# A change to a kernel

A Trainium2 kernel in raw Bass. Each change is traced through the code before it is run; then its result is given, and at the end why.

## The inputs

From the reference program:

~~~python
D_MODEL = 1024
BATCH = 1
SEQ = 512
DEPTH = 2
HEAD_DIM = 64
ROPE_DIMS = HEAD_DIM // 4
ROPE_THETA = 500000.0
Q_BLOCK = 128
CONV_W = 3
CONV_WIDTH = 512
DIFF_HEADS = 4
DIFF_V_DIM = 2 * HEAD_DIM
NSA_HEADS = 8
NSA_GROUPS = 2
NSA_HPG = NSA_HEADS // NSA_GROUPS
CMP_BLOCK = 32
CMP_STRIDE = 16
SEL_BLOCK = 64
SEL_TOPK = 16
N_LOCAL_SEL = 2
WINDOW = 512
PHI_HIDDEN = 128
BRANCH_WIDTH = 512
N_BRANCHES = 3
D_FF = 2816
ALPHA = (2 * DEPTH) ** 0.25
BETA = (8 * DEPTH) ** -0.25
LN_EPS = 1e-5
NEG = -1e30
BIG = 1e30
COL_SIZES = (CONV_WIDTH, CONV_WIDTH, CONV_WIDTH,
             DIFF_HEADS * 2 * HEAD_DIM, DIFF_HEADS * 2 * HEAD_DIM, DIFF_HEADS * DIFF_V_DIM,
             NSA_HEADS * HEAD_DIM, 6 * NSA_GROUPS * HEAD_DIM, N_BRANCHES * NSA_HEADS,
             N_BRANCHES * D_MODEL)
D_IN = sum(COL_SIZES)
SPLIT_POINTS = tuple(int(c) for c in np.cumsum(COL_SIZES)[:-1])
N_MIXERS = 2
N_A_LAYERS = (DEPTH + 1) // 2
N_B_LAYERS = DEPTH // 2
RMS_EPS = 1e-6
def setup_inputs(seed=0):
    out = dict(first_inputs(seed))
    for name, value in second_inputs(seed + 1).items():
        if name != "x":
            out[name + "_2"] = value
    return out
def setup_inputs(seed=0):
    import zlib
    import numpy as np
    out = dict(_drawn_inputs(seed))
    spreads = {}
    factors = {'diff_lambda': 2.957,
     'diff_subln': 6.569,
     'ffn_conv_b': 3.234,
     'a_gate_b_2': 8.0,
     'b_w1_2': 8.0,
     'b_w2_2': 8.0,
     'b_a0_2': 3.055,
     'b_a1_2': 3.023,
     'b_a2_2': 3.154,
     'b_gn_b_2': 8.0,
     'nsa_cmp_pos': 4.416,
     'a_conv_b_2': 3.256,
     'a_b_out_2': 3.48}
    for name, (base, spread) in spreads.items():
        noise = np.random.default_rng([zlib.crc32(name.encode()), seed]).standard_normal(out[name].shape)
        drawn = base * np.exp(spread * noise) if base else spread * noise
        out[name] = __import__('jax').numpy.asarray(drawn.astype(out[name].dtype))
    for name, factor in factors.items():
        out[name] = (out[name] * factor).astype(out[name].dtype)
    return out
~~~

## The kernel

This version passes the check below. Parts that the changes do not touch are left out, as marked.

~~~python
import concourse.bass as bass
from concourse import mybir
from concourse.alu_op_type import AluOpType as ALU
from contextlib import ExitStack
import math
import numpy as np
F32 = mybir.dt.float32
F32R = mybir.dt.float32r
ACT = mybir.ActivationFunctionType
AXX = mybir.AxisListType.X
P = 128
S = 512
# ... lines 13 to 56 left out
for _name, _n in (("ident", P), ("rot", P), ("maskneg", P), ("mean", P), ("cmask", ST * NCMP),
# ... lines 58 to 102 left out
NHR = D // HD
P2COL = {}
_at = 0
for _name, _n in (("ln", 2 * 6 * KT), ("mem_norm", KT), ("conv_w", 4 * KT), ("conv_b", KT), ("b_in", 2 * KT),
                  ("gate_b", 2 * KT), ("lam", KT), ("b_out", KT), ("mu", 6 * KT), ("w0", KT), ("a0", KT), ("k_k", KT),
                  ("k_a", KT), ("r_k", KT), ("gn_g", KT), ("gn_b", KT), ("rms_eps", 1), ("gn_eps", 1)):
    P2COL[_name] = (_at, _n)
    _at += _n
NPAR2 = _at
C2COL = {}
_at = 0
for _name, _n in (("mask1", 2 * P), ("mask2", 2 * P), ("upper", SUB), ("lower", SUB), ("reset", S), ("ones", P), ("sel", 2 * NHR - 2)):
    C2COL[_name] = (_at, _n)
    _at += _n
NCST2 = _at
UNITS = [("diff", qi, hp) for qi in range(ST) for hp in range(DH // 2)] + \
        [(b, qi, w) for b in (0, 1) for qi in range(ST) for w in range(HPG // 2)]
NU = len(UNITS)
HEADS_OF = [2 if kind == "diff" else 4 for kind, _, _ in UNITS]
HEADS_BEFORE = [sum(HEADS_OF[:u]) for u in range(NU + 1)]
NHEADS = HEADS_BEFORE[NU]
U_SEL = DH // 2 * ST
U_CS = U_SEL - ST
NGATE = 3 * KT
Y_N = 12 + KT
assert NU == NGATE
B_BR = B_MERGE + NGATE
def build(nc, a, out, stop=None):
    ctx = ExitStack()
    with ctx:
        def sb(name, shape, dt=F32):
            return ctx.enter_context(nc.sbuf_tensor(name, shape, dt))
        def sem(name):
            return ctx.enter_context(nc.semaphore(name))
        ps = ctx.enter_context(nc.psum_tensor("ps", [P, 8, 512], F32))
        def both(name, shape):
            base = -(-nc.sbuf_base // 32) * 32
            whole = sb(name, shape)
            return whole, nc.alloc_sbuf_tensor_at(name + "_r", shape, F32R, offset=base)
        ARENA = 73
        arena_base = -(-nc.sbuf_base // 32) * 32
        sb("arena", [P, ARENA, S])
        def over(name, first, n, dt=F32):
            return nc.alloc_sbuf_tensor_at(name, [P, n, S], dt, offset=arena_base + first * S * 4)[:]
        ring, RL = both("ring", [P, RING, CHUNK])
        RHF, RH = both("rounded", [P, RING, CHUNK])
        X, XL = over("X", 0, KT), over("X_lo", 0, KT, F32R)
        AH = over("source_hi", 8, KT, F32R)
        XH, XHF = AH, AH.bitcast(F32)
        Z = over("Z", 16, 28)
        PROB, PT = Z[:, 0:8, :], Z[:, 8:12, :]
        Y, YL = over("Y", 44, 12), over("Y_lo", 44, 12, F32R)
        SCR = Y[:, 4:12, :]
        YB = over("YB", 56, ST).rearrange("p t (h d) -> p t h d", h=DH)
        YC = over("YC", 60, ST).rearrange("p t (h d) -> p t h d", h=NH)
        DV = over("DV", 64, ST)
        def tiles(*parts):
            return [t[:, i, :] for t in parts for i in range(t.shape[1])]
        SWAP = over("SWAP", 68, 2)
        NB = NG * NCMP
        BLK = SCR[:, 0:4, :].rearrange("p t s -> p (t s)")[:, 0:2 * 2 * 8 * NB].rearrange("p (a h e b) -> p a h e b", a=2, h=2, e=8)
        HB = SCR[0:NB, 6, 0:2 * P].rearrange("p (a h) -> p a h", a=2)
        YH = tiles(over("Y_hi_a", 28, 4, F32R), over("Y_hi", 16, 8, F32R))
        YLs = tiles(over("Y_lo_a", 44, 4, F32R), over("Y_lo_b", 24, 4, F32R), over("Y_lo_c", 36, 4, F32R))
        RS = sb("RS", [P, S])
        G0 = tiles(over("G0_a", 68, 5), over("G0_b", 53, 3))
        GATES = G0 + tiles(over("G1_a", 64, 4), over("G1_b", 32, 4), over("G2_a", 48, 4), over("G2_b", 40, 2), over("G2_c", 52, 1)) + [RS[:]]
        M, ML = G0, tiles(over("M_lo_a", 68, 5, F32R), over("M_lo_b", 53, 3, F32R))
        MR = tiles(over("M_hi", 56, KT, F32R))
        T1 = over("T1", 60, KT)
        FH, FL, FHR = over("F", 16, FT), over("F_lo", 16, FT, F32R), over("F_hi", 16 + FT, FT, F32R)
        FHRF = FHR.bitcast(F32)
        T = over("T", 8, KT)
        N, NL = over("N", 56, KT), over("N_lo", 56, KT, F32R)
        ZL2 = over("Z_lo", 16, 28, F32R)
        HW, HL = over("H", 16, HALF), over("H_lo", 16, HALF, F32R)
        HR = over("H_hi", 16 + HALF, HALF, F32R)
        HRF = HR.bitcast(F32)
        PART = over("PART", 48, KT)
        MEMT, CST2T, RELU = over("MEM", 64, 4), over("CST2", 68, 4), over("RELU", 68, 4)
# ... lines 183 to 189 stand in the diff
        PAR = sb("PAR", [P, NPAR])
        H = sb("PHI", [P, 2, NG, NCMP])
        KCC = sb("KCC", [P, 32])
        VCC = sb("VCC", [32, NG, HD])
        CS = sb("CS", [P, ST, NH, NCMP])
        CM = sb("CM", [P, 4, ST * NH])
        AM = sb("AM", [P, 2, 4, 4])
        LAM = sb("LAM", [P, 2 * HD + 8])
        MS = sb("MS", [P, 2, ST * DH])
        LE = sb("LE", [P, 2, 2, 2, P + 2])
        def cst(name):
            c, n = CCOL[name]
            return CST[:, c:c + n]
        def par(name, i=0, n=None):
            c, m = PCOL[name]
            return PAR[:, c + i:c + (m if n is None else i + n)]
        landed = [sem(f"landed{j}") for j in range(RING)]
        used = sem("used")
        x_in = [sem(f"x_in{h}") for h in range(2)]
        cst_in = sem("cst_in")
        par_in = sem("par_in")
        x_ready = sem("x_ready")
        out_done = sem("out_done")
        zc = sem("zc")
        tokc = sem("tokc")
        gsig = sem("gsig")
        rot = sem("rot")
        rope = sem("rope")
        cmpin = sem("cmpin")
        cmp_step = sem("cmp_step")
        cs_step = sem("cs_step")
        cs_tr = sem("cs_tr")
        cs_pt = sem("cs_pt")
        cs_av = sem("cs_av")
        cs_out = sem("cs_out")
        lam_step = sem("lam_step")
        at_sc = sem("at_sc")
        at_max = sem("at_max")
        at_exp = sem("at_exp")
        at_comb = sem("at_comb")
        at_tr = sem("at_tr")
        at_pta, at_ptd = sem("at_pta"), sem("at_ptd")
        at_av = sem("at_av")
        at_out = sem("at_out")
        yb_step = sem("yb_step")
        ytr = sem("ytr")
        y_hi, y_lo = sem("y_hi"), sem("y_lo")
        const_r = sem("const_r")
        w_hi, w_lo = sem("w_hi"), sem("w_lo")
        sg = sem("sg")
        kv_swap = sem("kv_swap")
        mg = sem("mg")
        x1pre = sem("x1pre")
        x2pre = sem("x2pre")
        x1 = sem("x1")
        up_a = sem("up_a")
        up_c = sem("up_c")
        up_g = sem("up_g")
        up_h = sem("up_h")
        ln = {k: sem(f"ln_{k}") for k in ("dve", "xc", "qadd", "sums", "act", "y", "hi")}
        LN_DVE, LN_FIRST, LN_SUM, LN_VAR = 3, 1, 2, 3
        LN_SHIFT, LN_MEAN, LN_SQMEAN = 1, 2, 3
        LN_ACT, LN_MCOPY, LN_MSQ, LN_STD = KT + 3, KT + 1, KT + 2, KT + 3
        SQ = [T1[:, 4, :], T1[:, 5, :]]
        QSUM, SHIFT, MEAN = T1[:, 6, :], T1[:, 7, :], T1[:, 7, :]
        JUNK = sb("JUNK", [P, 1])
        PAR2 = sb("PAR2", [P, NPAR2])
        LRU = sb("LRU", [P, 4, KT])
        MID = sb("MID", [P, 3, KT, RC])
        YC_ADD = LE[:].rearrange("p a b c t -> p (a b c t)")[:, 0:HPG * HD]
        MN = MEMT.rearrange("p t n -> p (t n)").rearrange("p (k s) -> p k s", k=KT)
        CST2 = CST2T.rearrange("p t n -> p (t n)")
        MK = Z[:, 8:12, :].rearrange("p k s -> p (k s)").rearrange("p (k s) -> p k s", k=KT)
        MV = Z[:, 12:16, :].rearrange("p k s -> p (k s)").rearrange("p (k n) -> p k n", k=2)
        MNH, MNL = [t.rearrange("p t n -> p (t n)").rearrange("p (k s) -> p k s", k=KT) for t in (MEM_HI, MEM_LO)]
        MNHF = MNH.bitcast(F32)
        MP = T[:, 0:4, :].rearrange("p k s -> p (k s)").rearrange("p (u h s) -> p u h s", u=2, h=MH)
        SPARE = RHF[:].rearrange("p j (e s) -> p (j e) s", e=2)
        VSGF = VSG[:].rearrange("p t n -> p (t n)")
        CSF = CS[:].rearrange("p t h n -> p (t h n)")
# ... lines 270 to 317 left out
        GB = sb("GB", [P, KT])
# ... lines 319 to 356 left out
        def _(sp):
# ... lines 358 to 362 left out
            sp.dma_start(CST[:], a["cst"]).then_inc(cst_in, 16)
# ... lines 364 to 374 left out
        def _(pe):
# ... lines 376 to 382 left out
            def tile(t, k):
                return t[k] if isinstance(t, list) else t[:, k, :]
            def w(j, k):
                return ring[:, j, k * P:k * P + P]
            def wh(j, k):
                return RH[:, j, k * P:k * P + P]
            def wl(j, k):
                return RL[:, j, k * P:k * P + P]
            def first_quad(split, bank, hi, lo, ready, base, step=1, banks_free=None, lanes=RING - 1, before=None, skewed=False):
                def step_of(k, j):
                    pe.wait_ge(ready, base + step * (k + 1))
                    if k == 0:
                        pe.wait_ge(w_lo, split + (j + 1))
                        if banks_free is not None:
                            pe.wait_ge(banks_free[0], banks_free[1] + (j + 1))
                    ins = three(ps[:, bank + j, :], wh(j, k), wl(j, k), tile(hi, k), tile(lo, k), k == 0, k == KT - 1)
                    if k == KT - 1:
                        ins.then_inc(used, 1)
                if skewed:
                    for j in range(2):
                        for k in range(2):
                            step_of(k, j)
                    for j in range(2):
                        step_of(2, j)
                    for k in range(3):
                        step_of(k, 2)
                for k in range(3 if skewed else 0, KT):
                    if before is not None and k == before[0]:
                        before[1]()
                    for j in range(lanes):
                        step_of(k, j)
                for j in range(lanes, RING):
                    if banks_free is not None:
                        pe.wait_ge(banks_free[0], banks_free[1] + (j + 1))
                    product(split + j, j, bank + j, hi, lo)
            def product(split, j, bank, hi, lo, mid=None):
                pe.wait_ge(w_lo, split + 1)
                for k in range(KT):
                    if mid is not None and k == KT - 2:
                        mid()
                    ins = three(ps[:, bank, :], wh(j, k), wl(j, k), tile(hi, k), tile(lo, k), k == 0, k == KT - 1)
                ins.then_inc(used, 1)
            def tokens(split, j, part, n):
                pe.wait_ge(w_lo, split + 1)
                for t in range(ST):
                    for e in range(2):
                        k, c = 2 * part + e, slice(t * P, t * P + P)
                        ins = three(ps[:, t, 0:n], XH[:, k, c], XL[:, k, c], RH[:, j, e * 512:e * 512 + n],
                                    RL[:, j, e * 512:e * 512 + n], k == 0, k == KT - 1)
                ins.then_inc(used, 1)
            def shift(l, i):
                pe.wait_ge(ln["dve"], (l * 2 + i) * 3 + LN_FIRST)
                mm(ps[:, 4, :], cst("mean"), X[:, 0, :], start=True, stop=True).then_inc(ln["sums"], 1)
            def sums(l, i):
                at = l * 2 + i
                pe.wait_ge(ln["dve"], at * LN_DVE + LN_SUM)
                mm(ps[:, 4, :], cst("mean"), RS[:], start=True, stop=False)
                pe.wait_ge(ln["qadd"], at * (KT - 3) + KT - 3)
                mm(ps[:, 5, :], cst("mean"), QSUM, start=True, stop=False)
            def sums_of(l, i, n):
                at, last = l * 2 + i, n == KT - 1
                pe.wait_ge(ln["xc"], at * KT + n + 1)
                ins = mm(ps[:, 4, :], cst("mean"), X[:, n, :], start=False, stop=last)
                if last:
                    ins.then_inc(ln["sums"], 1)
                pe.wait_ge(ln["act"], at * LN_ACT + n + 1)
                ins = mm(ps[:, 5, :], cst("mean"), SQ[n % 2], start=False, stop=last)
                if last:
                    ins.then_inc(ln["sums"], 1)
            def scores(l, u):
                kind, qi, which = UNITS[u]
                W = (qi + 1) * P
                if u > 0:
                    pe.wait_ge(at_exp, l * NU + u)
                for m in ((0, 1, 2, 3) if kind == "diff" else (0, 2, 1, 3)):
                    if kind == "diff":
                        h, o = 2 * which + m // 2, (m % 2) * HD
                        q, k = Z[o:o + HD, Z_DQ + h, qi * P:W], Z[o:o + HD, Z_DK + h, 0:W]
                    else:
                        o, r = (m // 2) * HD, 2 * which + m % 2
# ... lines 463 to 469 stand in the diff
                t = HEADS_BEFORE[u] + i
                if i == 0:
                    if kind == "diff":
                        pe.wait_ge(at_comb, l * (NU // 3) + u + 1)
                    else:
                        pe.wait_ge(at_exp, l * NU + u + 1)
                if i >= 2:
                    pe.wait_ge(at_pta, l * 2 * NU + 2 * u + i - 1)
                elif U_CS <= u < U_SEL:
                    pe.wait_ge(cs_pt, l * ST + u - U_CS + 1)
                elif u > U_SEL:
                    pe.wait_ge(at_ptd, l * 2 * (NU - U_SEL) + 2 * (u - 1 - U_SEL) + i + 1)
                elif u > 0:
                    pe.wait_ge(at_pta, l * 2 * NU + 2 * (u - 1) + i + 1)
                m = 2 * i if kind == "diff" else i
                for kb in range(qi + 1):
                    ins = nc.tensor.transpose(ps[:, 4 + t % 2, kb * P:kb * P + P],
                                              PROB[:, (u % 2) * 4 + m, kb * P:kb * P + P], cst("ident"))
                ins.then_inc(at_tr, 1)
            def values(l, u, i):
                kind, qi, which = UNITS[u]
                t = HEADS_BEFORE[u] + i
                if i == 0:
                    if u == 0:
                        pe.wait_ge(cs_step, l * 4 + 2)
                    elif U_CS <= u < U_SEL:
                        pe.wait_ge(cs_out, l * ST + u - U_CS + 1)
                    else:
                        pe.wait_ge(at_out, l * NU + u)
                if i < 2:
                    pe.wait_ge(at_pta, l * 2 * NU + 2 * u + i + 1)
                else:
                    pe.wait_ge(at_ptd, l * 2 * (NU - U_SEL) + 2 * (u - U_SEL) + i - 1)
                for kb in range(qi + 1):
                    if kind == "diff":
                        h = 2 * which + i
                        o, v = ps[:, 6, i * P:i * P + P], DV[:, kb, h * P:h * P + P]
                    else:
                        c = kind * P + (i // 2) * HD
                        o, v = ps[:, 6, i * HD:i * HD + HD], VSG[:, kb, c:c + HD]
                    ins = mm(o, PT[:, t % 4, kb * P:kb * P + P], v, start=(kb == 0), stop=(kb == qi))
                ins.then_inc(at_av, 1)
            for l in range(DEPTH):
                Q = l * (CPL // RING)
                W0 = l * SPL
                first_quad(W0, 0, XH, XL, x_ready, l * 16, 2, (zc, l * C_Z), 2 if l == 0 else RING - 1)
                with pe.Fori(1, Z_DQ // RING) as i:
                    for j in range(RING):
                        pe.wait_ge(zc, l * C_Z + i * RING + (j + 1))
                        product(W0 + i * RING + j, j, j, XH, XL)
                def rotate(r0, r1):
                    for r in range(r0, r1):
                        if r >= 4:
                            pe.wait_ge(rope, l * NR + r - 3)
                        mm(ps[:, 4 + r % 4, :], cst("rot"), Z[:, ROPE_TILES[r], :], start=True, stop=True).then_inc(rot, 1)
                pe.wait_ge(cst_in, 16)
                pe.wait_ge(const_r, 1)
                for q in range(Z_DQ // RING, C_Z // RING):
                    for j in range(RING):
                        pe.wait_ge(zc, l * C_Z + q * RING + (j + 1))
                        product(W0 + q * RING + j, j, j, XH, XL)
                    if q > Z_DQ // RING:
                        rotate((q - 1) * RING - Z_DQ, q * RING - Z_DQ)
                pe.wait_ge(zc, l * C_Z + C_Z + 4)
                for j in range(RING):
                    tokens(W0 + (B_VSG + j), j, j, VSG_N)
                rotate(Z_KC - Z_DQ, NR)
                pe.wait_ge(tokc, l * 8 + 4)
                for j in range(2):
                    tokens(W0 + (B_DV + j), j, j, DH * P)
                pe.wait_ge(rope, l * NR + NR)
                pe.wait_ge(cmpin, l + 1)
                for c in range(C_PHI):
                    kv, j = c // 2, (B_PHI + c) % RING
                    arrived(Q + (B_PHI + c) // RING, j)
                    for e in range(8):
                        ins = mm(ps[0:NB, 4 + kv, 0:P], BLK[:, kv, c % 2, e, :], w(j, e),
                                 start=(c % 2 == 0 and e == 0), stop=(c % 2 == 1 and e == 7))
                    ins.then_inc(used, 1)
                tokens(W0 + n_split(B_DV2), 2, 2, DH * P)
                pe.wait_ge(cmp_step, l * 6 + 2)
                tokens(W0 + n_split(B_DV2 + 1), 3, 3, DH * P)
                for kv in range(2):
                    ins = nc.tensor.transpose(ps[:, 6, kv * NB:kv * NB + NB], HB[:, kv, :], cst("ident")[0:NB, 0:NB])
# ... lines 554 to 569 left out
                def turn_cs(u, qi):
                    pe.wait_ge(cs_step, l * 4 + 4)
                    pe.wait_ge(at_pta, l * 2 * NU + 2 * u)
                    for h in range(NH):
                        ins = nc.tensor.transpose(ps[0:NCMP, 4 + h // 4, (h % 4) * P:(h % 4) * P + P], CS[:, qi, h, :], cst("ident"))
# ... lines 575 to 601 left out
                for c in range(4):
                    for t in range(ST):
                        ins = nc.tensor.transpose(ps[:, c, t * P:t * P + P], YB[:, t, c, :], cst("ident"))
# ... lines 605 to 607 left out
                for c in range(4):
                    for t in range(ST):
                        ins = nc.tensor.transpose(ps[:, 4 + c, t * P:t * P + P],
                                                  YC[:, t, 2 * c:2 * c + 2, :].rearrange("p h d -> p (h d)"), cst("ident"))
# ... lines 612 to 660 left out
            def rms_out(i):
                pe.wait_ge(out_add, OUT_AT[i] * (KT - 2) + KT - 2)
                mm(ps[:, 5, :], cst("mean"), QS, start=True, stop=False)
                pe.wait_ge(rms_sq, i * KT + KT)
                mm(ps[:, 5, :], cst("mean"), SQ2[(KT - 1) % 2], start=False, stop=True).then_inc(rms_var, 1)
            def mem_squares():
                pe.wait_ge(scaled, 4 + KT)
                pe.wait_ge(mem_y, 1)
                mm(ps[:, 5, 0:S2], cst("mean"), MSUM, start=True, stop=True)
                for t in range(2):
                    ins = mm(ps[:, 5, S2 + t:S2 + t + 1], MSUM[:, t * P:t * P + P], cst("mean")[:, 0:1], start=True, stop=True)
# ... lines 672 to 677 left out
            def gemm(first, tiles, hi, lo, free, base, src, bank=0, event=None, before=None, skewed=False, second=None, third=None):
# ... lines 679 to 684 left out
                if event is not None:
                    other = (bank + RING) % 8
                    for j in range(RING):
                        if j == 1:
                            pe.wait_ge(in_add, IN_AT[event] + 1)
                            mm(ps[:, other + 3, :], cst("mean"), SQX[:, 0, :], start=True, stop=True).then_inc(rms_var, 1)
# ... lines 691 to 706 left out
            def tail(l):
# ... lines 708 to 735 left out
                def turned2(qi):
                    pe.wait_ge(m_p, l * ST + qi + 1)
                    for kb in range(2):
                        if 1 <= qi < ST - 1:
                            pe.wait_ge(m_pt, l * 2 * ST + 2 * (qi - 1) + kb + 1)
                        for h in range(MH):
                            ins = nc.tensor.transpose(ps[:, MEM_TURNED[qi] + kb, h * P:h * P + P],
                                                      MP[:, qi % 2, h, kb * P:kb * P + P], cst("ident"))
# ... lines 744 to 806 left out
            for c in range(C_MK):
                if c == 4:
                    for n in range(KT):
                        pe.wait_ge(rms_sq, 7 * KT + n + 1)
                        ins = mm(ps[:, 0, :], cst("mean"), SQX[:, n, :], start=(n == 0), stop=(n == KT - 1))
# ... lines 812 to 923 left out
            def turn_tokens(u):
# ... lines 925 to 928 left out
                for e, src in enumerate((BH, KH)):
                    for n in range(2):
                        ins = nc.tensor.transpose(ps[:, o, (2 * e + n) * P:(2 * e + n) * P + P], src[:, n0 + n, t], cst("ident"))
                ins.then_inc(rw["tr"], 1)
                for n in range(2):
                    ins = nc.tensor.transpose(ps[:, o + 1, n * P:n * P + P], VH[:, n0 + n, t], cst("ident"))
# ... lines 935 to 943 left out
            def key_grams(u):
# ... lines 945 to 952 left out
                for q in range(QU):
                    ins = nc.tensor.transpose(ps[:, o + 2, q * P:q * P + P], X0[:, q, :], cst("ident"))
# ... lines 955 to 1004 left out
            def turn_output(u):
# ... lines 1006 to 1010 left out
                for n in range(2):
                    nc.tensor.transpose(ps[:, bank, n * P:n * P + P], YTOK[:, 2 * n:2 * n + 2, :].rearrange("p q i -> p (q i)"), cst("ident"))
# ... lines 1013 to 1056 left out
        def _(act):
# ... lines 1058 to 1070 left out
            def squared(l, i, n):
                at = l * 2 + i
                if n == KT - 1:
                    av(JUNK[:], cst("eps"), ACT.Sqrt)
# ... lines 1075 to 1078 left out
            def layer_norm(l, i, bias, following):
# ... lines 1080 to 1084 left out
                av(RS[:], QSUM, ACT.Sqrt, bias=cst("eps")).then_inc(s["act"], 1)
# ... lines 1086 to 1116 left out
            for l in range(DEPTH):
# ... lines 1118 to 1153 left out
                def turned(u):
                    W = (UNITS[u][1] + 1) * P
                    for i in range(2):
# ... lines 1157 to 1160 left out
                        av(PT[:, t % 4, 0:W], ps[:, 4 + t % 2, 0:W], ACT.Copy).then_inc(at_pta, 1)
                def exps(u):
                    W = (UNITS[u][1] + 1) * P
# ... lines 1164 to 1166 left out
                    for m in range(4):
                        ins = av(PROB[:, (u % 2) * 4 + m, 0:W], ps[:, m, 0:W], ACT.Exp, bias=AM[:, u % 2, 1, m:m + 1],
# ... lines 1169 to 1177 left out
                for u in range(NU):
# ... lines 1179 to 1193 left out
                    if u == U_SEL + 5:
                        act.wait_ge(yb_step, l * 4 + 2)
                        av(MS[:, 1, :], MS[:, 0, :], ACT.Sqrt, bias=cst("eps"), scale=1.0 / P).then_inc(yb_step, 1)
# ... lines 1197 to 1658 left out
        def _(dve):
# ... lines 1660 to 1704 left out
                dve.drain()
                for n in range(RING):
                    tt(X[:, n, :], X[:, n, :], SHIFT, ALU.subtract).then_inc(s["xc"], 1)
                def squares(n):
                    dve.wait_ge(s["act"], at * LN_ACT + n + 1)
                    tt(QSUM, SQ[0] if n == 1 else QSUM, SQ[n % 2], ALU.add).then_inc(s["qadd"], 1)
                def ahead_of(n):
                    stt(X[:, n, :], xl[:, n, :], ALPHA, SHIFT, ALU.mult, ALU.subtract)
                    dve.drain()
                    stt(X[:, n, :], XHF[:, n, :], ALPHA, X[:, n, :], ALU.mult, ALU.add)
                dve.drain()
                tt(RS[:], X[:, 0, :], X[:, 1, :], ALU.add)
                squares(1)
                ahead_of(RING)
                for n in (2, 3):
                    dve.drain()
                    tt(RS[:], RS[:], X[:, n, :], ALU.add)
                    squares(n)
                for n in range(RING, KT):
                    dve.drain()
                    dve.wait_ge(used, ready + each * (n + 1))
                    tt(X[:, n, :], X[:, n, :], ps[:, n - RING, :], ALU.add).then_inc(s["xc"], 1)
                    if n + 1 < KT:
                        ahead_of(n + 1)
                    if n < KT - 2:
                        dve.drain()
                        ins = tt(RS[:], RS[:], X[:, n, :], ALU.add)
                        if n == KT - 3:
                            ins.then_inc(s["dve"], 1)
                        squares(n)
            def maxima(l, u):
                W = (UNITS[u][1] + 1) * P
                dve.wait_ge(at_sc, l * NU + u + 1)
                v.tensor_reduce(AM[:, u % 2, 0, :], ps[:, 0:4, 0:W], AXX, ALU.max)
                dve.drain()
                ts(AM[:, u % 2, 1, :], AM[:, u % 2, 0, :], -SCALE, None, ALU.mult).then_inc(at_max, 1)
            def factors(l, u):
                kind, qi, which = UNITS[u]
                W = (qi + 1) * P
                dve.wait_ge(at_exp, l * NU + u + 1)
                v.reciprocal(AM[:, u % 2, 3, :], AM[:, u % 2, 2, :])
                dve.drain()
                if kind == "diff":
                    ts(AM[:, u % 2, 3, 1:4:2], AM[:, u % 2, 3, 1:4:2], LAM[:, 2 * HD + 5:2 * HD + 6], None, ALU.mult)
                    dve.drain()
                    for i in range(2):
                        b = (u % 2) * 4 + 2 * i
                        ts(PROB[:, b + 1, 0:W], PROB[:, b + 1, 0:W], AM[:, u % 2, 3, 2 * i + 1:2 * i + 2], None, ALU.mult)
                    dve.drain()
                    for i in range(2):
                        b = (u % 2) * 4 + 2 * i
                        ins = stt(PROB[:, b, 0:W], PROB[:, b, 0:W], AM[:, u % 2, 3, 2 * i:2 * i + 1], PROB[:, b + 1, 0:W], ALU.mult, ALU.add)
                    ins.then_inc(at_comb, 1)
                else:
                    f = AM[:, u % 2, 3, :].rearrange("p (g r) -> p g r", g=NG)
                    tt(f, f, unit_heads(GSIG[:, qi, 1 + kind, :], which), ALU.mult)
            def unit_heads(t, w):
                return t.rearrange("p (g w r) -> p w g r", g=NG, w=HPG // 2)[:, w]
            def turned(l, u):
                W = (UNITS[u][1] + 1) * P
                for i in range(2, HEADS_OF[u]):
                    t = HEADS_BEFORE[u] + i
                    dve.wait_ge(at_tr, l * NHEADS + t + 1)
                    if t >= 4:
                        dve.wait_ge(at_av, l * NHEADS + t - 3)
                    v.tensor_copy(PT[:, t % 4, 0:W], ps[:, 4 + t % 2, 0:W]).then_inc(at_ptd, 1)
            def outputs(l, u):
                kind, qi, which = UNITS[u]
                dve.wait_ge(at_av, l * NHEADS + HEADS_BEFORE[u + 1])
                if kind == "diff":
                    v.tensor_copy(YB[:, qi, 2 * which:2 * which + 2, :],
                                  ps[:, 6, 0:2 * P].rearrange("p (h d) -> p h d", h=2)).then_inc(at_out, 1)
                else:
                    o = YC_ADD.rearrange("p (h d) -> p h d", h=HPG)
                    tt(o, ps[:, 6, 0:HPG * HD].rearrange("p (h d) -> p h d", h=HPG),
                       AM[:, u % 2, 3, :].unsqueeze(2).to_broadcast([P, HPG, HD]), ALU.mult)
                    dve.drain()
                    y = YC[:, qi].rearrange("p (g w r) d -> p w g (r d)", g=NG, w=HPG // 2)[:, which]
                    tt(y, y, YC_ADD.rearrange("p (g e) -> p g e", g=NG), ALU.add).then_inc(at_out, 1)
            for n in range(KT):
# ... lines 1785 to 1792 stand in the diff
                lam4 = par("lam").rearrange("p (a b d) -> p a b d", a=2, b=2)
                tt(LAM[:, 0:2 * HD].rearrange("p (a d) -> p a d", a=2), lam4[:, :, 0, :], lam4[:, :, 1, :], ALU.mult)
                dve.drain()
                v.tensor_reduce(LAM[:, 2 * HD:2 * HD + 2], LAM[:, 0:2 * HD].rearrange("p (a d) -> p a d", a=2), AXX, ALU.add).then_inc(lam_step, 1)
                ts(LAM[:, 2 * HD + 6:2 * HD + 7], par("subln"), par("lam_keep"), None, ALU.mult)
                dve.wait_ge(zc, l * C_Z + 4 + Z_DQ)
                for c in range(4):
                    tt(SCR[:, 4 + c, :], Z[:, Z_AC + c, :], Z[:, Z_AV + c, :], ALU.mult)
                dve.drain()
                for c in range(4):
                    ts(Y[:, c, :], SCR[:, 4 + c, :], par("conv_a", 8 + c, 1), None, ALU.mult)
                for k in (1, 0):
                    dve.drain()
                    for c in range(4):
                        y = Y[:, c, 2 - k:S]
                        stt(y, SCR[:, 4 + c, 0:S - 2 + k], par("conv_a", 4 * k + c, 1), y, ALU.mult, ALU.add)
                dve.drain()
                for c in range(4):
                    tt(Y[:, c, :], Y[:, c, :], Z[:, Z_AB + c, :], ALU.mult)
                dve.drain()
                for r, t in enumerate(ROPE_TILES):
                    dve.wait_ge(rot, l * NR + r + 1)
                    tt(SCR[:, 4 + r % 2, :], ps[:, 4 + r % 4, :], cst("sin"), ALU.mult)
                    tt(Z[:, t, :], Z[:, t, :], cst("cos"), ALU.mult)
                    dve.drain()
                    tt(Z[:, t, :], Z[:, t, :], SCR[:, 4 + r % 2, :], ALU.add).then_inc(rope, 1)
                dve.wait_ge(kv_swap, l * 32 + 32)
                for kv in range(2):
                    for half in range(2):
                        p0 = PCOL["pos"][0] + kv * CMP_BLOCK + half * CMP_STRIDE
                        for g in range(NG):
                            for odd in range(2):
                                r = slice(odd * HD, odd * HD + HD)
                                src = Z[r, Z_KC + kv, :] if g == odd else SWAP[r, kv, :]
                                src = src.rearrange("p (n e two) -> p n e two", e=8, two=2)[:, half:half + NCMP, :, odd]
                                pos = PAR[r, p0 + odd:p0 + CMP_STRIDE:2].unsqueeze(1).to_broadcast([HD, NCMP, 8])
                                ins = tt(BLK[r, kv, half, :, g * NCMP:g * NCMP + NCMP].rearrange("p e n -> p n e"), src, pos, ALU.add)
                ins.then_inc(cmpin, 1)
                dve.wait_ge(cmp_step, l * 6 + 3)
                v.tensor_copy(H[:], ps[:, 6, 0:2 * NB].rearrange("p (a g n) -> p a g n", a=2, g=NG)).then_inc(cmp_step, 1)
                dve.wait_ge(cmp_step, l * 6 + 5)
                for g in range(NG):
                    o = g * HD
                    v.tensor_copy(KCC[o:o + HD, 0:NCMP], ps[o:o + HD, 4, g * 32:g * 32 + NCMP])
                v.tensor_copy(VCC[0:NCMP, :, :], ps[0:NCMP, 5, 0:NG * HD].rearrange("p (g d) -> p g d", g=NG)).then_inc(cmp_step, 1)
                dve.wait_ge(lam_step, l * 2 + 2)
                tt(LAM[:, 2 * HD + 4:2 * HD + 5], LAM[:, 2 * HD + 3:2 * HD + 4], LAM[:, 2 * HD + 2:2 * HD + 3], ALU.subtract)
                dve.drain()
                tt(LAM[:, 2 * HD + 5:2 * HD + 6], LAM[:, 2 * HD + 4:2 * HD + 5], par("lam_init"), ALU.subtract)
                maxima(l, 0)
                dve.wait_ge(cs_step, l * 4 + 1)
                cm = cst("cmask").rearrange("p (t n) -> p t n", t=ST)
                cv = cst("cvalid").rearrange("p (t n) -> p t n", t=ST)
                for qi in range(ST):
                    for g in range(NG):
                        tt(CS[:, qi, g * HPG:g * HPG + HPG, :],
                           ps[:, 6 + g, qi * P:qi * P + P].rearrange("p (h n) -> p h n", h=HPG)[:, :, 0:NCMP],
                           cm[:, qi].unsqueeze(1).to_broadcast([P, HPG, NCMP]), ALU.add)
                dve.drain()
                csf = CS[:].rearrange("p t h n -> p (t h) n")
                v.tensor_reduce(CM[:, 0, :], csf, AXX, ALU.max)
                dve.drain()
                tt(csf, csf, CM[:, 0, :].unsqueeze(2).to_broadcast([P, ST * NH, NCMP]), ALU.subtract).then_inc(cs_step, 1)
                def compressed_sums():
                    dve.wait_ge(cs_step, l * 4 + 3)
                    v.tensor_reduce(CM[:, 1, :], csf, AXX, ALU.add)
                    dve.drain()
                    for qi in range(ST):
                        ins = tt(CS[:, qi], CS[:, qi], cv[:, qi].unsqueeze(1).to_broadcast([P, NH, NCMP]), ALU.mult)
                    ins.then_inc(cs_step, 1)
                    v.reciprocal(CM[:, 2, :], CM[:, 1, :])
                    dve.drain()
                    dve.wait_ge(gsig, l + 1)
                    c2, c3 = [CM[:, i, :].rearrange("p (t h) -> p t h", t=ST) for i in (2, 3)]
                    tt(c3, c2, GSIG[:, :, 0, :], ALU.mult)
                def compressed_output(qi):
                    dve.wait_ge(cs_av, l * ST + qi + 1)
                    tt(YC[:, qi], ps[:, 6, :].rearrange("p (h d) -> p h d", h=NH),
                       CM[:, 3, qi * NH:qi * NH + NH].unsqueeze(2).to_broadcast([P, NH, HD]), ALU.mult).then_inc(cs_out, 1)
                compressed_sums()
# ... lines 1873 to 2148 left out
            def heads_channels():
                own = cst("ident")[0:NHR, 0:NHR].unsqueeze(2).to_broadcast([NHR, NHR, HD])
# ... lines 2151 to 2326 left out
        def _(pool):
# ... lines 2328 to 2348 left out
            nc.gpsimd.tensor_copy(ZI, cst("ident").unsqueeze(1).to_broadcast([P, QU, P]))
# ... lines 2350 to 2456 left out
def constants():
# ... lines 2458 to 2472 left out
    part = {
        "ident": np.eye(P, dtype=f), "rot": rot, "maskneg": np.where(k[None, :] > k[:, None], f(NEG), f(0)),
# ... lines 2475 to 2478 left out
def kernel(**inputs):
# ... lines 2480 to 2483 left out
    arrays = {
# ... lines 2485 to 2487 left out
        "cst": constants(), "par2": second_params(i), "cst2": second_constants(),
# ... lines 2489 to 2496 left out
~~~

## The check

Each version is built for the chip and then run in the instruction-level simulator with its race detector on. The run must end, and the outputs must be finite and agree with the reference within bounds. A version can fail by a data race, a semaphore race, a deadlock, NaN or inf, wrong values, a read of memory that it has not written, or a refusal by the build. The simulator fills memory that was never written with NaN and refuses most reads of bytes that still belong to an earlier tile. The race detector takes semaphore waits and drains, with what follows from them, as order. Queue order serves between TensorE's matmuls and transposes, except in the row-tile case below; on another engine it does not order a compute instruction's write after an earlier compute instruction's read, whatever the distance. It also counts as data races, when nothing orders them, two engines on one PSUM bank and 32-partition quadrant, reads included; two matmuls from different row tiles of one tiling mode into one bank and quadrant; and two Pool instructions in which different Q7 cores both read or both write the same 16 partitions, the cores being counted from each operand's start partition. A wait on an engine's compute instruction covers its earlier compute instructions. Most reads of SBUF or PSUM bytes last written under another tensor's name are refused, padding included.

## Change 1, to the kernel above

~~~diff
--- before.py
+++ after.py
@@ -183,7 +183,7 @@
         MEM_HI, MEM_LO = over("MEM_hi", 40, 4, F32R), over("MEM_lo", 52, 4, F32R)
         VSG = sb("VSG", [P, ST, VSG_N])
         const_base = -(-nc.sbuf_base // 32) * 32
-        CONST_R = sb("CONST_R", [P, 2 * P], F32R)
+        MASK = sb("MASK", [P, 2 * P], mybir.dt.bfloat16)
         SOLVE_TMP = nc.alloc_sbuf_tensor_at("SOLVE_TMP", [P, 2 * P], F32, offset=const_base)
         GSIG = sb("GSIG", [P, ST, 3, NH])
         CST = sb("CST", [P, NCST])
@@ -463,7 +463,7 @@
                         q, k = Z[o:o + HD, Z_NQ + r, qi * P:W], Z[o:o + HD, Z_KS + kind, 0:W]
                     mm(ps[:, m, 0:W], q, k, start=True, stop=False)
                 for m in range(4):
-                    ins = mm(ps[:, m, qi * P:W], CONST_R[:, 0:P], CONST_R[:, P:2 * P], start=False, stop=True)
+                    ins = mm(ps[:, m, qi * P:W], MASK[:, 0:P], MASK[:, P:2 * P], start=False, stop=True)
                 ins.then_inc(at_sc, 1)
             def turn(l, u, i):
                 kind, qi, which = UNITS[u]
@@ -1785,8 +1785,8 @@
                 dve.wait_ge(src_hi, n + 1)
                 remainder(XL[:, n, :], X[:, n, :], XHF[:, n, :], x_ready, 2)
             dve.wait_ge(cst_in, 16)
-            v.tensor_copy(CONST_R[:, 0:P], cst("ident"))
-            v.tensor_copy(CONST_R[:, P:2 * P], cst("maskneg")).then_inc(const_r, 1)
+            v.tensor_copy(MASK[:, 0:P], cst("ident"))
+            v.tensor_copy(MASK[:, P:2 * P], cst("maskneg")).then_inc(const_r, 1)
             for l in range(DEPTH):
                 C = l * CPL
                 dve.wait_ge(par_in, l * 16 + 16)
~~~

### Trace

1. The diff, in order.
 - Allocation: `CONST_R` ([P, 2P], F32R) becomes `MASK` ([P, 2P], bfloat16). `SOLVE_TMP`, `GSIG` and `CST` are not edited.
 - `scores`: the third matmul of each bank m = 0..3 takes both operands from `MASK`. It writes `ps[:, m, qi * P:W]`, then increments `at_sc`.
 - Vector prologue: two copies fill `MASK[:, 0:P]` and `MASK[:, P:2 * P]`, and the second increments `const_r`.

2. Who writes `MASK` before its first read? `dve.wait_ge(cst_in, 16)` precedes both copies, so `CST` has landed. PE executes `pe.wait_ge(const_r, 1)` before the q loop, and `scores` comes later. A wait on the second copy covers the first. All 256 columns are written, and this order closes.

3. Are the operands legal? Both are bfloat16 in SBUF, K = 128, M = 128, N = 128, and the output is fp32 in PSUM. The copies read fp32 and write 2-byte elements to SBUF, not PSUM. For u = 0, qi = 0, the output is columns 0:128 of bank m. For qi = 3, it is 384:512. Each stays inside one 2 KiB bank.

4. Does accumulation still work? The Q·K matmul has `start=True` over 0:W and the mask matmul has `start=False` over the last 128 columns. The Trainium skill's "PSUM — Partial Sum Buffer" says a matmul without `first_mm` adds where the bit is set. The bits are set by the first matmul, and the input dtype plays no part in that rule.

5. Are the values kept? Identity entries 0 and 1 are exact in bfloat16. `NEG` = -1e30 is within its range and rounds by less than one percent. A masked score remains near -1e30, whose exponential is 0; unmasked entries add 0. No wrong value comes from rounding.

6. What does the smaller size move? `const_base` is the base rounded to 32. `CONST_R` took 256 × 4 = 1024 bytes per partition. `MASK` takes 256 × 2 = 512. `SOLVE_TMP = nc.alloc_sbuf_tensor_at("SOLVE_TMP", [P, 2 * P], F32, offset=const_base)` still spans 1024 bytes, offsets 0 to 1024. Previously that range was exactly `CONST_R`.

7. What lies at offsets 512 to 1024 now? `GSIG` is [P, ST, 3, NH] = 4 × 3 × 8 × 4 = 384 bytes, at 512 to 896. `CST` then starts at 896, since 512 and 384 are both multiples of 32. `SOLVE_TMP` therefore covers all of `GSIG` and the first 128 bytes of `CST`, which are 32 fp32 columns.

8. Which constant sits there? The table begins `for _name, _n in (("ident", P), ("rot", P), ...`, so, with the offset starting at 0 as in the sibling tables, those columns are `cst("ident")[:, 0:32]`. Every transpose using the full identity reads them.

9. Is `GSIG` alive when `SOLVE_TMP` is used? Its printed readers are `factors` and `compressed_sums`, in the attention part. The name and placement put `SOLVE_TMP` in the later solve, beside `key_grams`. The lines writing it are left out, so the exact step is unseen; the `GSIG` overlap is probably harmless.

10. Is `ident` alive at that time? `turn_tokens(u)` transposes with `cst("ident")`, `key_grams(u)` transposes `X0[:, q, :]` with it, `turn_output(u)` does so too, and `heads_channels` reads `cst("ident")[0:NHR, 0:NHR]`. These repeat for each u. The printed load `sp.dma_start(CST[:], a["cst"])` precedes all this work, and no other load of `CST` is printed. Once the upper part of `SOLVE_TMP` is written, a later transpose with the identity reads bytes last written under another name. The check refuses that.

11. Could it surface as a race instead? The old design needed no wait to order `SOLVE_TMP` writes against identity reads. If PE transposes tokens for the next unit while the solve writes its temporary, the accesses are unordered. The waits are in omitted lines, so this is possible but not established.

12. Space shrinks by 512 bytes, so no allocation overflow arises. The arena aliases, placed before, do not move.

13. Weighing: the mask operand itself is sound. The overlap of `SOLVE_TMP` with the identity remains. A later identity read over foreign bytes follows on any schedule once the full temporary is written. A data race there is a strong rival, dependent on unseen waits. The forecast is the read of another tensor's data.

Verdict before the run: it reads memory that it has not written, or goes out of bounds (chance of passing: 5 in 100).

### Result

The version read memory that it had not written, or went out of bounds.

~~~text
RuntimeError: Attempt to read data for sbuf tensor CST (id: 58) accessed memory that's potentially conflicting with
  - SOLVE_TMP_93 (line 187, 
~~~

## Trying a fix

Steps 6 to 8 and 10 found this: line 187 in the cut message is `SOLVE_TMP`, and the refused read is of `CST`. `MASK` must reserve the 1024 bytes that `SOLVE_TMP` spans; widening its allocation to 4 * P bfloat16 columns does so and keeps the bfloat16 operands.

~~~diff
--- before.py
+++ after.py
@@ -184,5 +184,5 @@
         VSG = sb("VSG", [P, ST, VSG_N])
         const_base = -(-nc.sbuf_base // 32) * 32
-        MASK = sb("MASK", [P, 2 * P], mybir.dt.bfloat16)
+        MASK = sb("MASK", [P, 4 * P], mybir.dt.bfloat16)
         SOLVE_TMP = nc.alloc_sbuf_tensor_at("SOLVE_TMP", [P, 2 * P], F32, offset=const_base)
         GSIG = sb("GSIG", [P, ST, 3, NH])
~~~

512 bfloat16 columns take 1024 bytes per partition, so `SOLVE_TMP` again ends where `GSIG` begins, and `CST` and all later tensors return to their former addresses. The space total equals that of the passing kernel. The unused upper half of `MASK` is never read under its own name. The remaining risk is a wrong value from the bfloat16 mask that the stop hid, which is unlikely because the identity is exact and the bias stays near -1e30. Chance of passing: 94 in 100.

The patched version passed the check.

The run confirms that 1024 reserved bytes end the conflict; the patched version was not run on a chip. The patch cures the fault, since `SOLVE_TMP` again lies wholly inside the bytes reserved before `GSIG`. It adds no wait and keeps the bfloat16 operands. It gives up the 512 bytes per partition that the change had freed.

## Why change 1 failed

A tensor placed with `alloc_sbuf_tensor_at` reserves nothing of its own here: `GSIG` and `CST` are allocated after the buffer at `const_base`, by that buffer's size. Before the change, `CONST_R` ([P, 2 * P], F32R) and `SOLVE_TMP` ([P, 2 * P], F32) had equal sizes, and that equality alone kept the alias off its neighbours.

Only one load of `CST` is printed, so unless a left-out line loads it again, overwritten constants would stay overwritten, and a chip would likely compute wrong transposes without an error (not run).

The trace in hindsight. The forecast was right. Steps 6 and 7 decided it, and the result bears out their pair of names. Two details are false by the printed lines. Step 1 calls the mask matmul the third of each bank, but `scores` issues two matmuls per bank, Q·K and then the mask, so it is the second, and only the last of the four mask matmuls increments `at_sc`. Step 10 counts `heads_channels` among the readers that repeat for each u, but it takes no u. The forecast rests on neither. Step 8 took the offset 0 of `ident` from the sibling tables, since the start of that table is left out. Steps 9 and 10 rested on left-out lines for where `SOLVE_TMP` is written and whether its upper columns are; the result settles that a read of `CST` meets it. Step 11 rests on left-out lines too, for whether waits order `SOLVE_TMP` writes against identity reads. Its race remains unproven, but the patched version has no overlap of `SOLVE_TMP` with `CST` for it to arise on. Whether `GSIG` was harmed as well is not shown by the message.

To carry over. When a change shrinks the dtype or shape of a buffer, look for tensors placed with `alloc_sbuf_tensor_at` over its bytes, and compare their bytes with the new reservation and with what is allocated next.
